# A change to a kernel

A Trainium2 kernel in Tile. Each change is traced through the code before it is run; then its result is given, and at the end why.

## The inputs

From the reference program:

~~~python
D_MODEL = 1024
BATCH = 1
SEQ = 128
DEPTH = 2
DEC_BATCH = 1
DEC_SEQ = 256
PAST_LEN = 128
GRID_W = 64
HEAD_DIM = 64
NA_HEADS = 4
GQA_Q_HEADS = 8
GQA_KV_HEADS = 2
MLSTM_HEADS = 4
NA_WIN_ROWS = 8
NA_WIN_COLS = 16
Q_BLOCK = 128
MLSTM_CHUNK = 64
ROPE_BASE = 10000.0
EPS = 1e-6
NEG = -1e30
NA_W = NA_HEADS * HEAD_DIM
GQA_QW = GQA_Q_HEADS * HEAD_DIM
GQA_KW = GQA_KV_HEADS * HEAD_DIM
ML_W = MLSTM_HEADS * HEAD_DIM
N_GATES = 4 * MLSTM_HEADS
MIX_WIDTH = NA_W + GQA_QW + ML_W
IN_SIZES = (NA_W, NA_W, NA_W, GQA_QW, GQA_KW, GQA_KW, ML_W, ML_W, ML_W, ML_W, N_GATES)
IN_WIDTH = 3 * NA_W + GQA_QW + 2 * GQA_KW + 4 * ML_W + N_GATES
FF_HIDDEN = ((8 * D_MODEL + 3 * 256 - 1) // (3 * 256)) * 256
kernel_name = 'hybrid_na_gqa_mlstm_diffusion_step'
_drawn_inputs = setup_inputs
def setup_inputs(seed: int = 0) -> dict:
    key = jax.random.key(seed)
    ks = jax.random.split(key, 20)
    nrm = lambda k, shape, s: jax.random.normal(k, shape, jnp.float32) * s
    gate_offset = jnp.array([0.0, 3.0, 0.0, 3.0], jnp.float32)[None, :, None]
    return {
        'x_prompt': nrm(ks[0], (BATCH, SEQ, D_MODEL), 1.0),
        'x_sample': nrm(ks[1], (DEC_BATCH, DEC_SEQ, D_MODEL), 1.0),
        'cache_na_kv': nrm(ks[2], (DEC_BATCH, DEPTH, 2, NA_HEADS, PAST_LEN, HEAD_DIM), 1.0),
        'cache_gqa_kv': nrm(ks[3], (DEC_BATCH, DEPTH, 2, GQA_KV_HEADS, PAST_LEN, HEAD_DIM), 1.0),
        'state_mlstm_C': nrm(ks[4], (DEC_BATCH, DEPTH, 2, MLSTM_HEADS, HEAD_DIM, HEAD_DIM), HEAD_DIM ** -0.5),
        'state_mlstm_n': nrm(ks[5], (DEC_BATCH, DEPTH, 2, MLSTM_HEADS, HEAD_DIM), 0.5),
        'state_mlstm_m': nrm(ks[6], (DEC_BATCH, DEPTH, 2, MLSTM_HEADS), 1.0),
        'c': nrm(ks[7], (DEC_BATCH, D_MODEL), 1.0),
        'c_ctx': nrm(ks[8], (D_MODEL,), 1.0),
        'w_in': nrm(ks[9], (DEPTH, D_MODEL, IN_WIDTH), D_MODEL ** -0.5),
        'b_gates': (nrm(ks[10], (DEPTH, 4, MLSTM_HEADS), 0.1) + gate_offset).reshape(DEPTH, N_GATES),
        'w_out': nrm(ks[11], (DEPTH, MIX_WIDTH, D_MODEL), MIX_WIDTH ** -0.5),
        'g_norm': 1.0 + nrm(ks[12], (DEPTH, 4, D_MODEL), 0.02),
        'g_qk': 1.0 + nrm(ks[13], (DEPTH, 2, HEAD_DIM), 0.02),
        'g_mlstm': 1.0 + nrm(ks[14], (DEPTH, ML_W), 0.02),
        'na_bias': nrm(ks[15], (DEPTH, NA_HEADS, 2 * NA_WIN_ROWS - 1, 2 * NA_WIN_COLS - 1), 0.02),
        'w_ada': nrm(ks[16], (DEPTH, D_MODEL, 6 * D_MODEL), 0.5 * D_MODEL ** -0.5),
        'b_ada': nrm(ks[17], (DEPTH, 6 * D_MODEL), 0.02),
        'w_gu': nrm(ks[18], (DEPTH, D_MODEL, 2 * FF_HIDDEN), D_MODEL ** -0.5),
        'w_down': nrm(ks[19], (DEPTH, FF_HIDDEN, D_MODEL), FF_HIDDEN ** -0.5),
    }
def setup_inputs(seed=0):
    import zlib
    import numpy as np
    out = dict(_drawn_inputs(seed))
    spreads = {}
    factors = {}
    for name, (base, spread) in spreads.items():
        noise = np.random.default_rng([zlib.crc32(name.encode()), seed]).standard_normal(out[name].shape)
        drawn = base * np.exp(spread * noise) if base else spread * noise
        out[name] = jnp.asarray(drawn.astype(out[name].dtype))
    for name, factor in factors.items():
        out[name] = (out[name] * factor).astype(out[name].dtype)
    return out
~~~

## The kernel

This version passes the check below. Parts that the changes do not touch are left out, as marked.

~~~python
import itertools
from contextlib import ExitStack
import concourse.bass as bass
import concourse.tile as tile
from concourse import mybir
from concourse._compat import with_exitstack
F32 = mybir.dt.float32
F32R = mybir.dt.float32r
BF16 = mybir.dt.bfloat16
AF = mybir.ActivationFunctionType
ALU = mybir.AluOpType
AX = mybir.AxisListType
PSUM = bass.MemoryType.PSUM
D = 1024
DEPTH = 2
# ... lines 16 to 20 left out
C_ID, C_SC, C_MNEG, C_COS, C_SIN, C_NID, C_SI, C_SF, C_FL, C_END = (
# ... lines 22 to 30 left out
):
    nc = tc.nc
    V, A, PE, G, SP = nc.vector, nc.scalar, nc.tensor, nc.gpsimd, nc.sync
    cp = ctx.enter_context(tc.tile_pool(name="cp", bufs=1))
    wp = ctx.enter_context(tc.tile_pool(name="wp", bufs=4))
    hp = ctx.enter_context(tc.tile_pool(name="hp", bufs=2))
    ap_ = ctx.enter_context(tc.tile_pool(name="ada", bufs=2))
    tp = ctx.enter_context(tc.tile_pool(name="tp", bufs=2))
    ov = ctx.enter_context(tc.tile_pool(name="ov", bufs=1))
    dp = ctx.enter_context(tc.tile_pool(name="dp", bufs=2, space=bass.MemoryType.DRAM))
    crow = tp.tile([16, 128], F32, tag="g2", name="crow", bufs=4)
# ... lines 42 to 44 left out
    SP.dma_start(cst[:, 0:C_MNEG], consts[:, 0:C_MNEG])
    x = cp.tile([128, 3, D], F32, name="x")
    for i in range(3):
        SP.dma_start(x[:, i], x_sample[0, (i - 1) * 128:i * 128] if i else x_prompt[0])
    ident = cst[:, C_ID:C_ID + 128]
    flip = cst[:, C_FL:C_FL + 128]
    A.preload_act_table_set(LNEXP)
    grow = tp.tile([64, 128], F32, tag="g2", name="grow", bufs=4)
# ... lines 53 to 60 stand in the diff
    scol = cp.tile([128, 8, 32], F32, name="scol")
# ... lines 62 to 71 stand in the diff
    Bmod = cp.tile([128, 2, 2, 2, 8], F32, name="Bmod")
    sg0 = tp.tile([16, 128], F32, tag="g2", name="sg0", bufs=4)
    A.activation(sg0, crow, AF.Exp, scale=-1.0)
    V.tensor_scalar(sg0, sg0, 1.0, None, ALU.add)
    V.reciprocal(sg0, sg0)
    V.tensor_tensor(crow, crow, sg0, ALU.mult)
    identr = cp.tile([128, 128], F32R, name="identr")
    nidr = cp.tile([64, 64], F32R, name="nidr")
    trir = cp.tile([128, 2, 128], F32R, name="trir")
    def mm3(out, wh, wl, xh, xl, start, stop):
        PE.matmul(out, lhsT=wh, rhs=xh, start=start, stop=False)
        PE.matmul(out, lhsT=wh, rhs=xl, start=False, stop=False)
        PE.matmul(out, lhsT=wl, rhs=xh, start=False, stop=stop)
    def split(raw, n=1024, dst=None):
        if dst:
            hi, lo = dst
        else:
            hi = wp.tile([128, 1024], F32R, tag="hi", name="hi")
            lo = wp.tile([128, 1024], F32R, tag="lo", name="lo")
        a = A.activation(hi[:, :n], raw, AF.Copy)
        v = V.tensor_tensor(lo[:, :n], raw, hi[:, :n].bitcast(F32), ALU.subtract)
        split.ins = [a.ins, v.ins]
        return hi, lo
    def raw_of(parts):
        raw = wp.tile([128, 1024], F32, tag="raw", name="raw", bufs=3)
        for dst, src in parts(raw):
            SP.dma_start(dst, src)
        return raw
    def w_parts(w, r0, nk, c0, nf):
        src = w[r0:r0 + nk * 128, c0:c0 + nf].rearrange("(k p) f -> p k f", p=128)
        return lambda raw: [(raw[:, :nk * nf].rearrange("p (k f) -> p k f", k=nk), src)]
    def load_k(w, r0, nk, c0, nf, dst=None):
# ... lines 104 to 106 left out
    def rstd_from(dst, ss, scale):
        A.activation(dst, ss, AF.Ln, bias=eps, scale=scale)
        A.activation(dst, dst, AF.Exp, scale=-0.5)
    Gt = {}
    class Ada:
        def __init__(self, steps, pp, ptag, pool=None):
            self.pp, self.ptag, self.pool, self.on_v = pp, ptag, pool, pool is not None
            self.chunks = [(*st, kk) for st in steps for kk in range(4)]
# ... lines 115 to 117 left out
        def issue(self, l, vec, half, kk):
            e0 = vec * D + half * 512
            if kk == 0 and vec in (2, 5):
                for n, src in enumerate((b_ada[l, e0:e0 + 512], g_norm[l, vec // 3 * 2 + 1, half * 512:half * 512 + 512])):
# ... lines 122 to 128 stand in the diff
                self.n += 1
                self.acc = self.pool[self.n % 2][:, 2048:3072].rearrange("p (s f) -> p s f", s=2)
            acc = self.acc
            for k2 in range(2):
                k = 2 * kk + k2
                for s in range(2):
                    if k == 0:
                        A.activation(acc[:, s], raw[:, k2], AF.Copy, scale=scol[:, k, s:s + 1])
                    else:
                        V.scalar_tensor_tensor(acc[:, s], raw[:, k2], scol[:, k, s:s + 1], acc[:, s],
                                               ALU.mult, ALU.add)
            if kk < 3:
                return
            self.later += [lambda: self.sum_v(l, vec, half, acc)]
        def sum_v(self, l, vec, half, acc):
# ... lines 144 to 150 stand in the diff
                V.tensor_tensor(rows, ps, gbn[:, half, 0], ALU.add)
                self.gate(l, vec, half, rows)
            else:
                V.tensor_copy(rows, ps)
                self.later.insert(0, lambda: self.cols(l, vec, half, rows))
        def gate(self, l, vec, half, acc):
            if half == 0:
                Gt[l, vec // 3 * 2 + 1] = ap_.tile([128, 2, D], F32, tag="G", name="G", bufs=1)
# ... lines 159 to 164 left out
        def mul_p(self, l, vec, half, kk, raw):
# ... lines 166 to 170 left out
            if kk == 0:
                self.acc = ap_.tile([128, 128], F32, tag="acc", name="acc", bufs=2)
            acc = self.acc
# ... lines 174 to 196 left out
        def tick(self, n=1):
            for _ in range(n):
                if self.chunks and len(self.pend) < 3:
                    self.issue(*self.chunks.pop(0))
                if self.later:
                    f = self.later.pop(0)
                    if f:
                        f()
                    if not self.on_v:
                        continue
                if self.pend and (len(self.pend) > 2 or not self.chunks):
                    (self.mul_v if self.on_v else self.mul_p)(*self.pend.pop(0))
        def finish(self):
            while self.chunks or self.pend or self.later:
                self.tick()
    def ada_start(pp):
        big = [hp.tile([128, 3, 4, 256], F32, tag=f"hT{a}", name=f"sraw{a}") for a in range(2)]
        more = ov.tile([128, 4, 4, 256], F32, tag="ov", name="sraw2")
        slots = [b[:, n] for b in big for n in range(3)] + [more[:, n] for n in range(4)]
        b1 = cp.tile([128, 8], F32, name="b1")
        V.tensor_scalar(b1, bcol[:, 0, 1], 1.0, None, ALU.add)
        def load_q(q):
            r = {}
            for h in range(2):
                for vec in range(2):
                    n = 4 * q + 2 * h + vec
                    raw = slots[n % 10]
                    e0 = vec * D + q * 256
# ... lines 225 to 238 left out
        def mod_cols(q, ps):
            cps = pp.tile([128, 512], F32, tag="b", name="scp")
            for vec in range(2):
                rows = ap_.tile([128, 128], F32, tag="acc", name="srows", bufs=2)
# ... lines 243 to 245 left out
            for n in range(2):
                f = 2 * q + n
                b, a = (cps[:, 4 * vec + 2 * n:4 * vec + 2 * n + 2] for vec in range(2))
                V.tensor_scalar(Bmod[:, 0, 0, :, f], b, bcol[:, 0, 0, f:f + 1], None, ALU.add)
                am = V.tensor_scalar(Amod[:, 0, 0, :, f], a, b1[:, f:f + 1], gcol[:, 0, 0, f:f + 1],
                                     ALU.add, ALU.mult)
# ... lines 252 to 260 stand in the diff
        A.activation(ss[:, 0:1], ss[:, 0:1], AF.Exp, scale=-0.5)
        return ss[:, 0:1]
    HALVES = (slice(0, 512), slice(512, 1024))
    def post(i, halves, dst, g):
        rs = sumsq_rstd(halves)
        for n, h in enumerate(halves):
            V.tensor_tensor(dst[:, HALVES[n]], h, g[:, min(i, 1), HALVES[n]], ALU.mult)
# ... lines 268 to 274 stand in the diff
            V.tensor_scalar(t[:, h], x[:, i, h], rs, None, ALU.mult)
        return t
    def norm_T(l, which, i, hT, t, kh, ps):
        s = 0 if i == 0 else 1
        u = tp.tile([128, 512], F32, tag="g2", name="xm", bufs=4)
# ... lines 280 to 282 left out
        for k4 in range(4):
            k = 4 * kh + k4
            dst = u[:, k4 * 128:(k4 + 1) * 128]
            src = ps[:, k4 * 128:(k4 + 1) * 128]
# ... lines 287 to 293 left out
    def new_hT():
        return [hp.tile([128, 8, 384], F32R, tag=f"hT{a}", name=f"hT{a}") for a in range(2)]
    def mixers(l, ma, mp, mn, pp, banks, h1T, steps, pairs, tails):
        ada = Ada(steps, pp, "sm")
        wl_in, wl_out = w_in[l], w_out[l]
        late, ctx_m = ExitStack(), ExitStack()
        def out_parts(ch, half):
            cs = HALVES[half]
            if ch in (0, 3):
                return w_parts(wl_out, 768 if ch == 0 else 0, 2, half * 512, 512)
            j0 = 2 * (ch - 1)
            def parts(raw):
                rv = raw.rearrange("p (k f) -> p k f", k=2)
                return [(rv[64 * w:64 * w + 64],
                         wl_out[256 + 256 * w + 64 * j0:256 + 256 * w + 64 * (j0 + 2), cs].rearrange(
                             "(j p) f -> p j f", p=64)) for w in range(2)]
            return parts
# ... lines 311 to 313 left out
        def gu_parts(kc):
            def parts(raw):
                rv = raw.rearrange("p (k g f) -> p k g f", k=2, g=2)
# ... lines 317 to 319 left out
        FEATS_M = (1536, 1664, 1792, 1920)
        FEATS_N = (256, 0, 384, 128)
        todo = tok_parts(768, 512)
# ... lines 323 to 345 stand in the diff
            ahead(n)
            return [t.rearrange("p (k f) -> p k f", k=nk) for t in w]
        def feat(sink):
            hi, lo = weights(8)
# ... lines 350 to 384 left out
                        u = tp.tile([128, 512], F32, tag="g2", name="xm", bufs=4)
# ... lines 386 to 395 left out
                xt = [norm_x(0), norm_x(1), norm_x(2, ma.tile([128, D], F32, tag="m4", name="xn2", bufs=3))]
# ... lines 397 to 415 left out
                tri = tp.tile([128, 256], F32, tag="g2", name="tri", bufs=4)
# ... lines 417 to 441 left out
        first = tok_first(2048)
# ... lines 443 to 445 left out
        share = ov.tile([128, 4096], F32, tag="ov", name="share")
        wg_raw = tp.tile([128, 8, 32], F32, tag="g2", name="wg_raw", bufs=4)
# ... lines 448 to 453 left out
        for i, ps in itertools.chain(pss, first):
# ... lines 455 to 465 left out
        m0 = mp.tile([64, 1], F32, name="m0")
# ... lines 467 to 472 left out
        for k2 in range(2):
            for n in range(2):
                for g in range(4):
                    k = 2 * g + k2
                    PE.matmul(gps[32 * g:32 * g + 32, :384], lhsT=wg_raw[:, k], rhs=h1T[n][:, k].bitcast(F32),
                              start=k2 == 0 and n == 0, stop=k2 == 1 and n == 1)
        grows = ma.tile([128, 384], F32, tag="m4", name="grows", bufs=3)
        A.activation(grows, gps[:, :384], AF.Identity, bias=bg)
        qTm = mn.tile([128, 2, 384], F32, tag="qT", name="qTm")
        kTm = mn.tile([128, 2, 512], F32, tag="kT", name="kTm")
        vg = mp.tile([128, 4, 128], F32, name="vg")
# ... lines 484 to 490 stand in the diff
        ropec = mp.tile([128, 2, 2, 64], F32, name="ropec")
        ropes = mp.tile([128, 2, 2, 64], F32, name="ropes")
        def gqk_ops():
            V.tensor_scalar(gqk[:, 0], gqk[:, 0], 0.125, None, ALU.mult)
            for q in range(2):
                V.tensor_tensor(ropec[:, q], COS, gqk[:, q].unsqueeze(1).broadcast_to([128, 2, 64]), ALU.mult)
# ... lines 497 to 502 left out
        def qk_norm(ps, nh, which, i):
            z = tp.tile([128, 8, 64], F32, tag="g2", name="z", bufs=4)
# ... lines 505 to 515 left out
            def square():
                st["t1"] = t1 = tp.tile([128, 8, 64], F32, tag="g2", name="t1", bufs=4)
# ... lines 518 to 542 left out
                t2 = tp.tile([128, 2, 512], F32, tag="t4", name="t2")[:, 0].rearrange("p (h d) -> p h d", h=8)
# ... lines 544 to 555 left out
        def to_T(srcs, dst):
            ps = pp.tile([128, 512], F32, tag="sm", name="tT")
            for b, src in enumerate(srcs):
                PE.transpose(ps[:, b * 128:(b + 1) * 128], src[:, 0:2].rearrange("p h d -> p (h d)"), ident)
            n = len(srcs)
            pv = ps[:, :n * 128]
            A.activation(dst, pv if len(dst.shape) == 2 else pv.rearrange("p (b t) -> p b t", b=n), AF.Copy)
# ... lines 563 to 574 left out
        def projections():
            yield from tok(512, lambda i, ps: qk_norm(ps, 8, 0, i))
            for j in range(2):
                yield from feat(copy_to(qTm[:, j]))
            for j in range(2):
                yield from feat(copy_to(kTm[:, j, 0:384], scale=0.125))
            yield from tok(256, k_sink)
            yield from tok(256, vn_sink)
            N["q"] = mn.tile([128, 2, 384], F32, tag="qT", name="qTn")
            N["k"] = mn.tile([128, 2, 512], F32, tag="kT", name="kTn")
# ... lines 585 to 590 stand in the diff
            hi, lo = w
            for k2 in range(2):
                k = 2 * ch + k2
                mm3(ps, mixT[0][:, k, tk], mixT[1][:, k, tk], hi[:, k2], lo[:, k2],
# ... lines 595 to 623 stand in the diff
                    jobs.pop(0)()
        run("fftf")
        sips = pp.tile([128, 2, 512], F32, tag="pt", name="sips")
        PE.matmul(sips[0:64, 0, :384], lhsT=cst[:, C_SI:C_SI + 64], rhs=grows, start=True, stop=True)
        PE.matmul(sips[0:64, 1, :384], lhsT=cst[:, C_SF:C_SF + 64], rhs=grows, start=True, stop=True)
        R1 = mp.tile([64, 384], F32, name="R1")
        R = mp.tile([64, 2, 384], F32, tag="R", name="R")
# ... lines 631 to 633 left out
        A.activation(R2, R2, AF.Exp, scale=-1.0)
        A.activation(R2, R2, AF.Ln, bias=ones[0:64, 0:1])
# ... lines 636 to 662 left out
        A.activation(R3, R3, AF.Exp, scale=-1.0)
        Rm = ma.tile([64, 256], F32, tag="m4", name="Rm", bufs=3)
        V.tensor_scalar(Rm, R1[:, 128:384], m0, None, ALU.subtract)
        Rw = ma.tile([64, 128], F32, tag="m4", name="Rw", bufs=3)
        A.activation(Rw, R2[:, 0:128], AF.Exp, bias=mend[:, 1:2])
        Craw = ma.tile([65, 8, 64], F32, tag="m4", name="Craw", bufs=3)
# ... lines 669 to 681 left out
        kps = pp.tile([128, 512], F32, tag="sm", name="kps")
        for j in range(2):
            PE.transpose(kps[:, j * 128:(j + 1) * 128], kTm[:, j, 0:128], ident)
        kml = mn.tile([128, 4, 64], F32, tag="ktok", name="kml")
        V.tensor_copy(kml, kps[:, 0:256].rearrange("p (h d) -> p h d", h=4))
        run("f")
        cps = pp.tile([128, 512], F32, tag="sm", name="cps")
# ... lines 689 to 694 left out
        Rh = mp.tile([64, 2, 384], F32R, tag="R", name="Rh")
        A.activation(Rh[:, 0], R1, AF.Copy)
        V.tensor_tensor(Rh[:, 1], R1, Rh[:, 0].bitcast(F32), ALU.subtract)
        units = [(j, dr) for j in range(2) for dr in range(2)]
# ... lines 699 to 733 left out
        hml = mn.tile([128, 3, 4, 64], F32, tag="n3", name="hml")
# ... lines 735 to 737 left out
            nd = pp.tile([128, 512], F32, tag="sm", name="nd")
# ... lines 739 to 760 left out
                ht = ma.tile([128, 3, 2, 64], F32, tag="m4", name="ht", bufs=3)
# ... lines 762 to 764 left out
        ctp = pp.tile([128, 512], F32, tag="sm", name="ctp")
# ... lines 766 to 770 left out
        for hd in range(2):
# ... lines 772 to 781 left out
        decq = ma.tile([128, 2, 2, 256], F32, tag="m4", name="decq", bufs=3)
# ... lines 783 to 788 left out
        kw = ma.tile([128, 2, 4, 64], F32, tag="m4", name="kw", bufs=3)
# ... lines 790 to 793 left out
        cop = pp.tile([128, 512], F32, tag="sm", name="cop")
# ... lines 795 to 798 left out
        Cout = tp.tile([65, 8, 64], F32, tag="t4", name="Cout")
# ... lines 800 to 802 left out
        A.activation(sigo, sigo, AF.Ln, bias=ones[:, 0:1])
        A.activation(sigo, sigo, AF.Exp, scale=-1.0)
# ... lines 805 to 810 left out
        run("sffss")
        m_sum(3)
        kcg = mn.tile([128, 2, 64], F32, tag="gk", name="kcg")
        G.dma_start(kcg, cache_gqa[0, l, 0].rearrange("h t d -> t h d"))
        sq = ma.tile([128, 12, 64], F32, tag="m4", name="sq", bufs=3)
        hm12 = hml.rearrange("p i h d -> p (i h) d")
        A.activation(sq, hm12, AF.Square)
        s12 = mp.tile([128, 12], F32, name="s12")
        V.tensor_reduce(s12, sq, AX.X, ALU.add)
        run("s" * len(jobs) + "ff")
        rstd_from(s12, s12, 1.0 / 64)
        to_T([heads.pop(("k", i)) for i in range(3)] + [kcg], kTg)
        run("ftf")
        V.tensor_tensor(hm12, hm12, s12.unsqueeze(2).broadcast_to([128, 12, 64]), ALU.mult)
        V.tensor_tensor(sigo, sigo, hml.rearrange("p i h d -> p i (h d)"), ALU.mult)
        class Unit:
            def __init__(self, blocks, nkb, vsrc, mix, bias=None):
                self.blocks, self.nkb, self.vsrc, self.mix, self.bias = blocks, nkb, vsrc, mix, bias
            def score(self):
                nu, nk = len(self.blocks), self.nkb * 128
                bias = self.bias() if self.bias else None
                sc = pp.tile([128, 2, 512], F32, tag="sc", name="sc")
                for u, (qT, kT) in enumerate(self.blocks):
                    qT, kT = qT(), kT()
                    for ch in range(2):
                        for hd in range(2):
                            pr = slice(64 * hd, 64 * hd + 64)
                            cc = 64 * ((ch + hd) % 2)
                            PE.matmul(sc[cc:cc + 64, hd, u * nk:(u + 1) * nk], lhsT=qT[pr, cc:cc + 64], rhs=kT[pr],
                                      start=True, stop=bias is None)
                if bias is not None:
                    for hd in range(2):
                        PE.matmul(sc[:, hd, 0:256], lhsT=flip, rhs=bias[:, hd], start=False, stop=True)
                self.nm = nm = mn.tile([128, 2, 2, 4], F32, name="nm", bufs=3)
                self.sv = sc[:, :, :nu * nk].rearrange("p h (u k) -> p h u k", u=nu)
                V.tensor_reduce(nm[:, 0, :, :nu], self.sv, AX.X, ALU.max, negate=True)
            def soft(self):
                nu, nk, nm = len(self.blocks), self.nkb * 128, self.nm
                self.P = P = tp.tile([128, 2, 512], F32, tag="t4", name="P")
                Pv = P[:, :, :nu * nk].rearrange("p h (u k) -> p h u k", u=nu)
                for hd in range(2):
                    for u in range(nu):
                        A.activation(Pv[:, hd, u], self.sv[:, hd, u], AF.Exp, bias=nm[:, 0, hd, u:u + 1],
                                     accum_out=nm[:, 1, hd, u:u + 1])
                V.reciprocal(nm[:, 1, :, :nu], nm[:, 1, :, :nu])
                if nu == 1:
                    for hd in range(2):
                        V.tensor_scalar(Pv[:, hd, 0], Pv[:, hd, 0], nm[:, 1, hd, 0:1], None, ALU.mult)
                else:
                    V.tensor_tensor(Pv, Pv, nm[:, 1, :, :nu].unsqueeze(3).broadcast_to([128, 2, nu, nk]), ALU.mult)
            def transpose(self):
                n = len(self.blocks) * self.nkb
                pt = pp.tile([128, 2, 512], F32, tag="pt", name="ptp")
                self.PT = tp.tile([128, 2, 512], F32, tag="t4", name="PT")
                for hd in range(2):
                    for b in range(n):
                        PE.transpose(pt[:, hd, b * 128:(b + 1) * 128], self.P[:, hd, b * 128:(b + 1) * 128], ident)
                A.activation(self.PT[:, :, :n * 128], pt[:, :, :n * 128], AF.Copy)
            def values(self):
                nu, nkb = len(self.blocks), self.nkb
                av = pp.tile([128, 512], F32, tag="sm", name="av")
                for u in range(nu):
                    for b in range(nkb):
                        for hd in range(2):
                            PE.matmul(av[64 * hd:64 * hd + 64, u * 128:(u + 1) * 128], lhsT=self.vsrc(u, b, hd),
                                      rhs=self.PT[:, hd, (u * nkb + b) * 128:(u * nkb + b + 1) * 128],
                                      start=b == 0, stop=b == nkb - 1)
                ks, tk = self.mix
                pv = av[:, 0:nu * 128]
                to_mix(pv if nu == 1 else pv.rearrange("p (j t) -> p j t", j=nu), ks, tk)
        def tile_slice(i):
# ... lines 882 to 889 stand in the diff
                        lambda u, b, hd: vn[:, 0, u * 128 + 64 * hd:u * 128 + 64 * hd + 64],
# ... lines 891 to 902 stand in the diff
            V.tensor_tensor(nbv, nbv, cst[:, C_MNEG:C_MNEG + 64].unsqueeze(1).broadcast_to([128, 12, 64]), ALU.add)
        for i in (1, 2):
            for j in range(2):
                n_units.append(Unit([(lambda j=j, i=i: N["q"][:, j, tile_slice(i)], lambda j=j: N["k"][:, j, 128:512])], 3,
                                    lambda u, b, hd, j=j: vn[:, 1 + b, j * 128 + 64 * hd:j * 128 + 64 * hd + 64],
                                    (6 + j, tile_slice(i)),
# ... lines 909 to 1014 stand in the diff
    def ffn(l, fa, fb, pp, steps, h2T, first, tail):
        NB = FF // 128
        ctx_l = ExitStack()
        spare = []
        ada = Ada(steps, pp, "gu", spare)
        fT = {}
        def gu_raw(b2):
            r = []
            if b2 == 1:
                spare.extend(hp.tile([128, 3072], F32, tag=f"hT{a}", name=f"spare{a}") for a in range(2))
            for g in range(2):
                if b2 % 2:
                    raw = spare[g][:, 0:2048].rearrange("p (k f) -> p k f", k=8)
                else:
                    raw = fb.tile([128, 8, 256], F32, tag="rgu", name="rgu", bufs=2)
                c0 = g * FF + b2 * 256
                SP.dma_start(raw, w_gu[l, :, c0:c0 + 256].rearrange("(k p) f -> p k f", p=128))
# ... lines 1032 to 1038 stand in the diff
            V.tensor_tensor(lo, rv, hi.bitcast(F32), ALU.subtract)
            return hi, lo
        def gmm(ps, w, a, e):
            for k in range(8):
                mm3(ps[:, a:e], w[0][:, k], w[1][:, k], h2T[0][:, k, a:e], h2T[1][:, k, a:e], k == 0, k == 7)
# ... lines 1044 to 1053 left out
        def gu_first():
            tm = [pp.tile([128, 512], F32, tag=f"facc{2 - n // 2}", name=f"gu{n}") for n in range(4)]
            t2 = pp.tile([128, 512], F32, tag="facc0", name="guT")
            w = [[t.rearrange("p (k f) -> p k f", k=2) for t in p] for p in first]
            raws = gu_raw(1)
# ... lines 1059 to 1091 left out
        def gu(b2, raws=None, ready=(), then=None):
# ... lines 1093 to 1104 left out
        def down_w(b, dst=None):
            return load_k(w_down[l], b * 128, 1, 0, 1024, dst)
        def down_mm(b, w, i, halves=(0, 1)):
# ... lines 1108 to 1114 left out
        facc = [[pp.tile([128, 512], F32, tag=f"facc{i}", name=f"facc{i}") for _ in range(2)] for i in range(3)]
        for b2 in range(1, NB // 2):
            gu(b2, *(started if b2 == 1 else ()))
            if b2 < NB // 2 - 1:
                for b in (2 * b2 - 2, 2 * b2 - 1):
                    w = down_w(b)
                    for i in range(3):
                        down_mm(b, w, i)
                    if b2 > 1:
                        with tc.issue_after(w[2]), tc.issue_after(w[3]):
                            ada.tick(2)
        ada.finish()
        last = range(NB - 4, NB)
        flat = [[t.rearrange("p k f -> p (k f)") for t in slots[n]] for n in range(2)]
        ws = [down_w(b, flat[n - 2] if n > 1 else None) for n, b in enumerate(last)]
        with tc.issue_after(fT["silu"]):
            lnexp = A.preload_act_table_set(LNEXP)
        tc.keep_in_program_order(lnexp)
        ctx_l.enter_context(tc.issue_after(lnexp.ins))
        more = l + 1 < DEPTH
        nh = new_hT() if more else None
        nw = [w_parts(w_in[l + 1], kc * 256, 2, 2048, 512) for kc in range(4)] if more else []
        pairs, tails, xn = [], [], {}
# ... lines 1138 to 1141 left out
        def down(i, halves=(0, 1), bs=range(4)):
# ... lines 1143 to 1182 left out
    class Pools:
        def __init__(self, pools, bufs):
            self.p, self.b = pools, bufs
        def tile(self, shape, dt, tag=None, name=None, bufs=None):
            tag = tag or name
            return self.p[tag].tile(shape, dt, tag=tag, name=name, bufs=bufs or self.b.get(tag, 1))
# ... lines 1189 to 1192 left out
        def mixed(self, stack):
            stack.close()
            for tag in ("sc", "sm", "pt"):
                self.p[tag] = stack.enter_context(
                    tc.tile_pool(name=f"p_{tag}", bufs=1, space=PSUM, reuse_waits="tile"))
    for l in range(DEPTH):
        with tc.tile_pool(name="ma", bufs=1, reuse_waits="tile") as ma, \
                tc.tile_pool(name="mb", bufs=1, reuse_waits="tile") as mb, \
                tc.tile_pool(name="mn", bufs=1, reuse_waits="tile") as mn, \
                tc.tile_pool(name="p_w", bufs=1, space=PSUM, reuse_waits="tile") as p_w, \
                ExitStack() as banks:
            pp = Pools({"w": p_w}, {"w": 3})
            pp.single(banks, 5)
            if l == 0:
                h1T, pairs, tails = new_hT(), [], []
            steps = [(l, v, h) for v in (3, 2, 4) for h in range(2)]
            if l == 0:
                ps = pp.tile([128, 512], F32, tag="b", name="cT")
                PE.transpose(ps[:, 0:16], crow, ident[0:16, 0:16])
                V.tensor_copy(scol[:, :, 0:2], ps[:, 0:16].rearrange("p (s k) -> p k s", s=2))
                ps = pp.tile([128, 512], F32, tag="b", name="cT2")
                PE.transpose(ps[:, 64:128], grow, ident[0:64, 0:64])
                PE.transpose(ps[:, 128:224], brow, ident[0:96, 0:96])
                V.tensor_copy(gcol, ps[:, 64:128].rearrange("p (l n k) -> p l n k", l=DEPTH, n=4))
                V.tensor_copy(bcol, ps[:, 128:224].rearrange("p (l n k) -> p l n k", l=DEPTH, n=6))
            h2 = mixers(l, ma, mb, mn, pp, banks, h1T, steps, pairs, tails)
        with tc.tile_pool(name="fa", bufs=1, reuse_waits="tile") as fa, \
                tc.tile_pool(name="fb", bufs=1, reuse_waits="tile") as fb, \
                tc.tile_pool(name="p_gu", bufs=1, space=PSUM, reuse_waits="tile") as p1, \
                tc.tile_pool(name="p_f0", bufs=1, space=PSUM, reuse_waits="tile") as p2, \
                tc.tile_pool(name="p_f1", bufs=1, space=PSUM, reuse_waits="tile") as p3, \
                tc.tile_pool(name="p_f2", bufs=1, space=PSUM, reuse_waits="tile") as p4:
            pp = Pools({"gu": p1, "facc0": p2, "facc1": p3, "facc2": p4}, {"gu": 2, "facc0": 2, "facc1": 2, "facc2": 2})
            steps = [(l, 5, 0), (l, 5, 1)]
            if l + 1 < DEPTH:
                steps += [(l + 1, v, h) for v in (0, 1) for h in range(2)]
            h1T, pairs, tails = ffn(l, fa, fb, pp, steps, *h2)
_INS = ['x_prompt', 'x_sample', 'cache_na_kv', 'cache_gqa_kv', 'state_mlstm_C', 'state_mlstm_n', 'state_mlstm_m',
        'c', 'c_ctx', 'w_in', 'b_gates', 'w_out', 'g_norm', 'g_qk', 'g_mlstm', 'na_bias', 'w_ada', 'b_ada',
        'w_gu', 'w_down']
_OUTS = [(1, 128, 1024), (1, 256, 1024), (1, 2, 2, 4, 128, 64), (1, 2, 2, 2, 128, 64), (1, 2, 2, 4, 64, 64),
         (1, 2, 2, 4, 64), (1, 2, 2, 4)]
# ... lines 1235 to 1266 left out
def kernel(**inputs):
# ... lines 1268 to 1275 left out
    for name, a in ins:
        arrays[f"in_{name}_dram"] = a
        args.append(nc.dram_tensor(f"in_{name}_dram", a.shape, _mybir.dt.from_np(a.dtype), kind="ExternalInput").ap())
# ... lines 1279 to 1284 left out
~~~

## The check

Each version is built for the chip and then run in the instruction-level simulator with its race detector on. The run must end, and the outputs must be finite and agree with the reference within bounds. A version can fail by a data race, a semaphore race, a deadlock, NaN or inf, wrong values, a read of memory that it has not written, or a refusal by the build. The simulator fills memory that was never written with NaN and refuses most reads of bytes that still belong to an earlier tile. Tile gives a tile its slot at its first write; tiles of one tag take their slots in the order in which the code first writes them, while other ready work may be reordered; a deadlock over slots is found when the kernel is built. The race detector takes semaphore waits and drains, with what follows from them, as order. Queue order serves between TensorE's matmuls and transposes, except in the row-tile case below; on another engine it does not order a compute instruction's write after an earlier compute instruction's read, whatever the distance. It also counts as data races, when nothing orders them, two engines on one PSUM bank and 32-partition quadrant, reads included; two matmuls from different row tiles of one tiling mode into one bank and quadrant; and two Pool instructions in which different Q7 cores both read or both write the same 16 partitions, the cores being counted from each operand's start partition. A wait on an engine's compute instruction covers its earlier compute instructions. Most reads of SBUF or PSUM bytes last written under another tensor's name are refused, padding included.

## Change 1, to the kernel above

~~~diff
--- before.py
+++ after.py
@@ -53,8 +53,8 @@
     A.dma_start(grow, g_norm.rearrange("l n (k p) -> (l n k) p", p=128))
     brow = tp.tile([96, 128], F32, tag="g2", name="brow", bufs=4)
     A.dma_start(brow, b_ada.rearrange("l (e p) -> (l e) p", p=128))
-    junk = cp.tile([128, 512], BF16, name="junk")
-    ones = cp.tile([128, 128], F32, name="ones")
+    junk = cp.tile([128, D], BF16, name="junk")
+    ones = cp.tile([128, 1], F32, name="ones")
     G.memset(ones, 1.0)
     eps = cp.tile([128, 1], F32, name="eps")
     G.memset(eps, EPS)
@@ -62,10 +62,9 @@
     V.memset(scol, 0.0)
     gbn = cp.tile([128, 2, 2, 128], F32, name="gbn")
     G.memset(gbn, 0.0)
-    pick = cp.tile([128, 2, 32], F32, name="pick")
+    pick = cp.tile([128, 33], F32, name="pick")
     V.memset(pick, 0.0)
-    for s in range(2):
-        V.memset(pick[:, s, s:s + 1], 1.0)
+    V.memset(pick[:, 1:2], 1.0)
     gcol = cp.tile([128, DEPTH, 4, 8], F32, name="gcol")
     bcol = cp.tile([128, DEPTH, 6, 8], F32, name="bcol")
     Amod = cp.tile([128, 2, 2, 2, 8], F32, name="Amod")
@@ -122,7 +121,7 @@
                     for s in range(2):
                         G.dma_start(gbn[s:128:32, half, n], src.rearrange("(g f) -> g f", g=4))
             raw = ap_.tile([128, 2, 512], F32, tag="araw", name="araw", bufs=3)
-            G.dma_start(raw, w_ada[l, kk * 256:(kk + 1) * 256, e0:e0 + 512].rearrange("(k p) f -> p k f", p=128))
+            SP.dma_start(raw, w_ada[l, kk * 256:(kk + 1) * 256, e0:e0 + 512].rearrange("(k p) f -> p k f", p=128))
             self.pend.append((l, vec, half, kk, raw))
         def mul_v(self, l, vec, half, kk, raw):
             if kk == 0:
@@ -144,7 +143,7 @@
             ps = self.ps("adap")[:, 0:128]
             for s in range(2):
                 for g in range(4):
-                    PE.matmul(ps[32 * g:32 * g + 32], lhsT=pick[:, s], rhs=acc[:, s, g * 128:(g + 1) * 128],
+                    PE.matmul(ps[32 * g:32 * g + 32], lhsT=pick[:, 1 - s:33 - s], rhs=acc[:, s, g * 128:(g + 1) * 128],
                               start=s == 0, stop=s == 1)
             rows = ap_.tile([128, 128], F32, tag="acc", name="acc", bufs=2)
             if vec in (2, 5):
@@ -252,9 +251,14 @@
             return am.ins
         return load_q, mod_sum, mod_cols
     def sumsq_rstd(halves):
+        if len(halves) == 1:
+            ss = tp.tile([128, 3], F32, name="ss", bufs=4)[:, 0:1]
+            A.activation(junk, halves[0], AF.Square, scale=1.0 / 32, accum_out=ss)
+            rstd_from(ss, ss, 1.0)
+            return ss
         ss = tp.tile([128, 3], F32, name="ss", bufs=4)
         for n, h in enumerate(halves):
-            A.activation(junk, h, AF.Square, scale=1.0 / 32, accum_out=ss[:, n:n + 1])
+            A.activation(junk[:, :512], h, AF.Square, scale=1.0 / 32, accum_out=ss[:, n:n + 1])
             if n == 0:
                 V.tensor_scalar(ss[:, 2:3], ss[:, 0:1], EPS, None, ALU.add)
         A.activation(ss[:, 0:1], ss[:, 1:2], AF.Ln, bias=ss[:, 2:3])
@@ -268,7 +272,7 @@
         for h in HALVES:
             V.scalar_tensor_tensor(x[:, i, h], dst[:, h], rs, x[:, i, h], ALU.mult, ALU.add)
     def norm_x(i, t=None):
-        rs = sumsq_rstd([x[:, i, h] for h in HALVES])
+        rs = sumsq_rstd([x[:, i]])
         if t is None:
             t = tp.tile([128, D], F32, tag="t4", name="xn")
         for h in HALVES:
@@ -323,23 +327,30 @@
         todo += [w_parts(wl_in, 0, 8, c0, 128) for c0 in FEATS_M]
         todo += tok_parts(1280, 256) + tok_parts(512, 256)
         todo += [w_parts(wl_in, 0, 8, c0, 128) for c0 in FEATS_N]
-        todo += [out_parts(ch, half) for half in range(2) for ch in range(3)]
-        todo += [out_parts(3, half) for half in range(2)]
+        first_out = [(out_parts(ch, half), 2 * half + ch // 3) for half in range(2) for ch in (0, 3)]
+        todo += first_out
+        todo += [out_parts(ch, half) for ch in (1, 2) for half in range(2)]
         todo += [gu_parts(kc) for kc in range(4)]
-        raws, ring = [], []
+        raws, spare, N = [], [], {}
         def ahead(n):
+            def start():
+                e = todo.pop(0)
+                e, slot = e if isinstance(e, tuple) else (e, 0)
+                raws.append((raw_of(e), slot))
             while len(pairs) < n and (raws or todo):
                 if not raws:
-                    raws.append(raw_of(todo.pop(0)))
-                if len(todo) + len(raws) in (3, 4):
-                    if not ring:
-                        ring.append(ov.tile([128, 4, 1024], F32R, tag="ov", name="ring"))
-                    r = 2 * (4 - len(todo) - len(raws))
-                    pairs.append(split(raws.pop(0), dst=(ring[0][:, r], ring[0][:, r + 1])))
-                else:
-                    pairs.append(split(raws.pop(0)))
+                    start()
+                if raws[0][1] and "done" not in N:
+                    break
+                raw, slot = raws.pop(0)
+                dst = None
+                if slot:
+                    if not spare:
+                        spare.extend(hp.tile([128, 3, 1024], F32R, tag=f"hT{a}", name=f"wT{a}") for a in range(2))
+                    dst = [t[:, slot - 1] for t in spare]
+                pairs.append(split(raw, dst=dst))
             while todo and len(raws) < 2:
-                raws.append(raw_of(todo.pop(0)))
+                start()
         def weights(nk, n=2):
             ahead(1)
             w = pairs.pop(0)
@@ -484,7 +495,6 @@
         vn = mn.tile([128, 4, 256], F32, name="vn")
         qTg = share[:, 1548:3084].rearrange("p (j t) -> p j t", j=4)
         kTg = share[:, 3084:3596]
-        N = {}
         heads = {}
         COS = cst[:, C_COS:C_COS + 128].rearrange("p (i d) -> p i d", i=2)
         SIN = cst[:, C_SIN:C_SIN + 128].rearrange("p (i d) -> p i d", i=2)
@@ -585,6 +595,7 @@
             for j in range(2):
                 yield from feat(copy_to(N["k"][:, j, 0:384]))
                 yield from feat(copy_to(N["q"][:, j], scale=0.125))
+            N["done"] = True
         oP, ws = [], {}
         def out_mm(ps, ch, i, w, first, last):
             tk = slice(i * 128, (i + 1) * 128)
@@ -595,29 +606,34 @@
                     first and k2 == 0, last and k2 == 1)
         def out_first():
             oP.extend(ma.tile([128, D], F32, tag="m4", name="oP", bufs=3) for _ in range(3))
-            for half in range(2):
-                ps = [pp.tile([128, 512], F32, tag="w", name="ops") for _ in range(3)]
-                for ch in range(3):
-                    w = weights(2)
-                    for i in range(3):
-                        out_mm(ps[i], ch, i, w, ch == 0, ch == 2)
-                        if ch == 2:
-                            A.activation(oP[i][:, HALVES[half]], ps[i], AF.Copy)
-                        yield
-        def out_second(i, half):
-            if not i:
-                ws[half] = weights(2, 1)
-            ps = pp.tile([128, 512], F32, tag="w", name="ops2")
-            out_mm(ps, 3, i, ws[half], True, True)
-            h = HALVES[half]
-            V.tensor_tensor(oP[i][:, h], ps, oP[i][:, h], ALU.add)
+            ps, w = {}, {}
+            for half, ch, i in [(0, 0, i) for i in range(3)] + [
+                    (half, ch, i) for i in range(3) for half, ch in ((0, 1), (1, 0), (1, 1))]:
+                if (half, ch) not in w:
+                    w[half, ch] = weights(2, 2)
+                if not ch:
+                    ps[half, i] = pp.tile([128, 512], F32, tag="w", name="ops")
+                out_mm(ps[half, i], 3 * ch, i, w[half, ch], not ch, bool(ch))
+                if ch:
+                    A.activation(oP[i][:, HALVES[half]], ps[half, i], AF.Copy)
+                yield
+        def out_second(i):
+            ps = [pp.tile([128, 512], F32, tag="w", name="ops2") for _ in range(2)]
+            for ch in (1, 2):
+                for half, h in enumerate(HALVES):
+                    if i == 0:
+                        ws[ch, half] = weights(2, min(2, 5 - 2 * ch - half))
+                    out_mm(ps[half], ch, i, ws[ch, half], ch == 1, ch == 2)
+                    if ch == 2:
+                        V.tensor_tensor(oP[i][:, h], ps[half], oP[i][:, h], ALU.add)
+                    yield
         work = itertools.chain(projections(), out_first())
         jobs = []
         done = [0]
         def run(plan):
             for c in plan:
                 if c == "f":
-                    next(work, None)
+                    next(work)
                 elif c == "t":
                     ada.tick()
                 elif c == "s" and jobs:
@@ -882,8 +898,8 @@
             return slice(i * 128, (i + 1) * 128)
         g_units = [Unit([(lambda j=j: qTg[:, j, 0:128], lambda: kTg[:, 0:128]) for j in range(4)], 1,
                         lambda u, b, hd: vg[:, 0, 64 * hd:64 * hd + 64], (slice(2, 6), slice(0, 128)))]
-        for j in range(4):
-            for i in (1, 2):
+        for i in (1, 2):
+            for j in range(4):
                 g_units.append(Unit([(lambda j=j, i=i: qTg[:, j, tile_slice(i)], lambda: kTg[:, 128:512])], 3,
                                     lambda u, b, hd: vg[:, 1 + b, 64 * hd:64 * hd + 64], (2 + j, tile_slice(i))))
         n_units = [Unit([(lambda j=j: N["q"][:, j, 0:128], lambda j=j: N["k"][:, j, 0:128]) for j in range(2)], 1,
@@ -891,12 +907,13 @@
                         (slice(6, 8), slice(0, 128)))]
         nbs = {}
         def load_bias(j):
-            nb = (mp if j else mn).tile([128, 2, 6, 64], F32, tag="R" if j else "n3", name="nb")
+            nb = (ma.tile([128, 2, 6, 64], F32, tag="m4", name="nb", bufs=3) if j else
+                  mp.tile([128, 2, 6, 64], F32, tag="R", name="nb"))
             for u in range(2):
                 for hd in range(2):
                     base = na_bias[l, 2 * j + hd]
                     src = bass.AP(base.tensor, base.offset + (5 - u) * 31 - 48, [[1, 64], [31, 6], [1, 64]])
-                    G.dma_start(nb[64 * u:64 * u + 64, hd], src)
+                    SP.dma_start(nb[64 * u:64 * u + 64, hd], src)
             nbs[j] = nb
         def mask_bias(j):
             nbv = nbs[j].rearrange("p h b c -> p (h b) c")
@@ -909,106 +926,99 @@
                                     lambda j=j, i=i: nbs[j][:, :, 4 - 2 * i:8 - 2 * i].rearrange("p h b c -> p h (b c)")))
         kcn = mn.tile([128, 4, 64], F32, tag="gk", name="kcn")
         G.dma_start(kcn, cache_na[0, l, 0].rearrange("h t d -> t h d"))
-        h2T = new_hT()
-        def norm1(i):
-            r = {}
-            def a():
-                r["rs"] = sumsq_rstd([oP[i][:, h] for h in HALVES])
-                for h in HALVES:
-                    V.tensor_tensor(oP[i][:, h], oP[i][:, h], Gt[l, 1][:, min(i, 1), h], ALU.mult)
-            def b():
-                for h in HALVES:
-                    V.scalar_tensor_tensor(x[:, i, h], oP[i][:, h], r["rs"], x[:, i, h], ALU.mult, ALU.add)
-            return [a, b]
+        h2T = []
         def tile_T(i, t, pool, tag, khs=(0, 1)):
+            if not h2T:
+                h2T.extend(new_hT())
             for kh in khs:
                 r = norm_T(l, 1, i, h2T, t, kh, pool.tile([128, 512], F32, tag=tag, name="trp"))
             return r
         for j in range(2):
             load_bias(j)
-        prev = g_units[0]
-        prev.score()
+        run("ftft")
         mps = pp.tile([128, 2, 512], F32, tag="pt", name="mps")
         for j in range(2):
             for i in range(3):
                 PE.transpose(mps[:, j, i * 128:(i + 1) * 128], sigo[:, i, j * 128:(j + 1) * 128], ident)
+        run("ft")
         to_mix(mps[:, :, 0:384], slice(0, 2), slice(0, 384))
-        run("t")
-        prev.soft()
-        run("fff")
-        for n, unit in enumerate(g_units[1:] + n_units[:1]):
-            unit.score()
-            prev.transpose()
-            if n < 6 or n == 8:
-                run("t")
-            elif n < 8:
-                j = n - 6
-                to_T([kcn[:, 2 * j:2 * j + 2]], N["k"][:, j, 384:512])
-            unit.soft()
-            run("f")
-            prev.values()
-            if n in (2, 3):
-                mask_bias(n - 2)
-            run("ft" if n % 2 else "")
+        run("f")
+        to_T([kcn[:, 0:2]], N["k"][:, 0, 384:512])
+        run("ftf")
+        to_T([kcn[:, 2:4]], N["k"][:, 1, 384:512])
+        run("ftftf")
+        units = [n_units[0], g_units[0], *n_units[1:], *g_units[1:]]
+        o = [out_second(i) for i in range(3)]
+        rs, xn = {}, {}
+        def step(c):
+            k, i = c[0], int(c[1])
+            if k == "b":
+                next(o[i])
+            elif k in "sq":
+                rs[i] = sumsq_rstd([oP[i] if k == "s" else x[:, i]])
+            elif k == "g":
+                V.tensor_tensor(oP[i], oP[i], Gt[l, 1][:, min(i, 1)], ALU.mult)
+            elif k == "x":
+                V.scalar_tensor_tensor(x[:, i], oP[i], rs[i], x[:, i], ALU.mult, ALU.add)
+            elif k == "y":
+                xn[i] = oP[i] if i < 2 else tp.tile([128, D], F32, tag="t4", name="xn")
+                V.tensor_scalar(xn[i], x[:, i], rs[i], None, ALU.mult)
+            elif k == "m":
+                mask_bias(i)
+            elif k == "A":
+                ahead(i)
+            elif k == "k":
+                keys_out()
+            elif k == "F":
+                ada.finish()
+            else:
+                tile_T(i, xn[i], pp, "w", (int(k),))
+        def play(plan):
+            for c in plan.split():
+                if c in "ft":
+                    run(c)
+                else:
+                    step(c)
+        def keys_out():
+            kps = pp.tile([128, 512], F32, tag="sm", name="kps")
+            for j in range(2):
+                PE.transpose(kps[:, j * 128:(j + 1) * 128], N["k"][:, j, 0:128], ident)
+            ko = mn.tile([128, 4, 64], F32, tag="ktok", name="ko")
+            A.activation(ko, kps[:, 0:256].rearrange("p (h d) -> p h d", h=4), AF.Copy)
+            G.dma_start(new_na[0, l, 0].rearrange("h t d -> t h d"), ko)
+        plans = (
+            ("", "t f f", "m0"),
+            ("t", "f", "m1"),
+            ("t", "f", ""),
+            ("t", "f", ""),
+            ("t", "f", "f k0"),
+            ("t", "b0", "b0"),
+            ("t", "b0", "b0"),
+            ("t", "f", "s0 g0 f"),
+            ("F0", "f", "x0 f"),
+            ("", "f", "q0 b1"),
+            ("", "b1", "b1 y0"),
+            ("", "b1", "00 s1"),
+            ("", "b2", "10 g1 x1"),
+            ("", "b2", "q1"),
+            ("", "y1 01", "11 A2 b2 b2 s2 g2 x2 A4 q2 y2"),
+        )
+        prev = None
+        for n, unit in enumerate(units + [None]):
+            if unit:
+                unit.score()
+            if prev:
+                prev.transpose()
+            play(plans[n][0])
+            if unit:
+                unit.soft()
+            play(plans[n][1])
+            if prev:
+                prev.values()
+            play(plans[n][2])
             prev = unit
-        u1, u2, u3, u4 = n_units[1:]
-        u1.score()
-        prev.transpose()
-        run("t")
-        u1.soft()
-        run("ff")
-        prev.values()
-        run("ftf")
-        kps = pp.tile([128, 512], F32, tag="sm", name="kps")
-        for j in range(2):
-            PE.transpose(kps[:, j * 128:(j + 1) * 128], N["k"][:, j, 0:128], ident)
-        ko = mn.tile([128, 4, 64], F32, tag="ktok", name="ko")
-        A.activation(ko, kps[:, 0:256].rearrange("p (h d) -> p h d", h=4), AF.Copy)
-        G.dma_start(new_na[0, l, 0].rearrange("h t d -> t h d"), ko)
-        run("ftf")
-        u2.score()
-        u1.transpose()
-        run("t")
-        u2.soft()
-        run("ff")
-        u1.values()
-        ahead(3)
-        run("ftf")
-        ahead(4)
-        ada.finish()
-        run("f")
-        n0, n1, n2 = (norm1(i) for i in range(3))
-        out_second(0, 0)
-        out_second(0, 1)
-        n0[0]()
-        u3.score()
-        u2.transpose()
-        n0[1]()
-        u3.soft()
-        ahead(3)
-        run("f")
-        u2.values()
-        t0 = norm_x(0, oP[0])
-        out_second(1, 0)
-        out_second(1, 1)
-        n1[0]()
-        u4.score()
-        u3.transpose()
-        n1[1]()
-        u4.soft()
-        tile_T(0, t0, pp, "w", (0,))
-        u3.values()
-        t1 = norm_x(1, oP[1])
-        u4.transpose()
-        tile_T(0, t0, pp, "w", (1,))
-        u4.values()
-        tile_T(1, t1, pp, "w")
-        for half in range(2):
-            out_second(2, half)
-        ahead(4)
-        n2[0]()
-        n2[1]()
-        t2 = norm_x(2)
+        t2 = xn[2]
+        assert next(work, None) is None and not jobs
         late.close()
         ctx_m.close()
         return h2T, pairs, lambda pool, tag: tile_T(2, t2, pool, tag)
@@ -1032,7 +1042,8 @@
                 r.append(raw)
             return r
         xring = fb.tile([128, 2, 8, 128], F32R, name="xring")
-        slots = [[t.rearrange("p (k f) -> p k f", k=8) for t in w] for w in first[:2]] + [(xring[:, 0], xring[:, 1])]
+        ring = ov.tile([128, 4, 8, 128], F32R, tag="ov", name="ring")
+        slots = [(ring[:, 0], ring[:, 1]), (ring[:, 2], ring[:, 3]), (xring[:, 0], xring[:, 1])]
         def gu_w(n, rv):
             hi, lo = slots[(n + 1) % 3]
             A.activation(hi, rv, AF.Copy)
~~~

### Trace

1. Hunks in order.
- a: `junk` [128,1024] BF16; `ones` [128,1].
- b: `pick` [128,33], column 1 set to one.
- c: `araw` loads move from Pool to SP.
- d: `sum_v` lhsT becomes `pick[:, 1 - s:33 - s]`.
- e, f: one-pass `sumsq_rstd`; `norm_x` uses it.
- g: `todo` reordered; three splits go to `wT0/wT1` (tags hT0/hT1, bufs 2), gated by `N["done"]`.
- h, i: `N` moves; the flag is set at the end of `projections`.
- j: new `out_first` and `out_second` (PSUM tag w, bufs 3; `oP` on m4); strict `next(work)`.
- k: `g_units` order.
- l: `nb` tags become R and m4; DMAs on SP.
- m: new schedule by `plans`; lazy `h2T`.
- n: ffn `ring` on tag ov.

2. Hunks a, b, d. For s=0 the slice is columns 1:33, with the one at local 0. For s=1 it is 0:32, with the one at local 1. Both equal the old `pick[:, s]`. The printed `ones` readers are `ones[0:64, 0:1]` and `ones[:, 0:1]`, which fit one column. Any other reader lies in lines left out.

3. Hunks e, f. Scale 1/32 squared gives sum/1024, and `rstd_from` adds `eps` as bias. The value is unchanged, and `junk` has the 1024 columns.

4. Hunk g. `first_out` slots are (ch0,half0)=0, (ch3,half0)=1, (ch0,half1)=2, (ch3,half1)=3, so `t[:, slot - 1]` runs 0..2 of three. The first `weights(2, 2)` comes after the flag. Its call order (0,0),(0,1),(1,0),(1,1) matches `todo`. `out_second(0)` asks ch1h0, ch1h1, ch2h0, ch2h1, also matching. Its n values are 2,2,1,0: the first pre-splits two pairs, the second adds ch2h1, and the last two add nothing. After that, `pairs` is empty. "A2" and "A4" split the four gu pairs, which take all four hi/lo slots. Pairs 3 and 4 take the ch2 slots, last read by "b2 b2", written before "A4". Pairs 1 and 2 take the ch1 slots, last read by the b2 of plans 12 and 13. The order is consistent.

5. hT tags. Live tiles are `h1T` and `wT`. `h2T` is first written at "00" (plan 11); `h1T` is finished after the projections, so its slot is free. ffn's `spare` then needs the `wT` slot, whose last reader is the final `out_first` matmul. Two slots suffice.

6. Count of "f". Old, from this point: 3 + 9 + 4, then 2+2+2+2+2+1+1 = 12, total 28, with exhausted calls tolerated. New: pre-plan 2+1+1+2+3 = 9; plans 2,1,1,1,2,0,0,2,2,1 = 12; total 21. `out_first` yields 12 (3+9), which matches the 12 in the plans, if the 9 are the remaining projection yields. The old total was 18 for `out_first` plus one spare or not: 28−18 = 10, against 9 here. The old `next(work, None)` allowed one call past the end, so 9 or 10 remain. The yields of `feat` and `tok` are left out, so the number cannot be fixed. With 10, the assertion `next(work, None) is None` still holds, since bare yields give None, but the last chunk would be traced late. With 9 the alignment is exact, and the trace continues on it.

7. Alignment with 9. Plan 0: `n_units[0].score()` reads `N["q"]` and `N["k"]`, all written. The f's cover (0,0,0),(0,0,1) in plan 0 and (0,0,2) in plan 1; chunk 0 needs mixT k 0,1, written by `to_mix(mps…)`. Plan 2's f is (half0, ch3, i0), needing k 6,7 for tile 0, from `units[0].values()` in iteration 1. Plan 3 is (1,0,0). Plan 4 is (1,1,0), then (0,1,1), which needs k 6 and 7 for tile 1. Units 2 and 3 are (i1,j0) and (i1,j1), valued in iterations 3 and 4; the third slot follows `prev.values()`. The read is covered. Plan 7 is (1,0,1),(1,1,1); plan 8 is (0,1,2),(1,0,2); plan 9 is (1,1,2). Unit 5's values come in iteration 6, in time. This exact fit supports 9.

8. PSUM tag w, three slots. After plan 1, ps[0,0..2] are open. Plan 2 closes ps[0,0], so (1,0) takes its slot and closes in plan 4; (0,1) also closes there. In plan 5, ps[0,2] stays open and `out_second(0)` takes two slots, closing both in plan 6. Plan 7 opens and closes (1,1). Plan 8 closes (0,2). Plan 9 closes (1,2), then b1 opens half 0; plan 10 opens half 1 and closes half 0; plan 11 closes half 1. "00" uses and frees one slot. b2 holds two slots from plan 13, and "01" and "11" rotate through the third. The count never exceeds three.

9. `out_second` inputs. ch1 needs k 2,3 and ch2 needs k 4,5. Tile 0 comes from `units[1]` (iteration 2). Tile 1 comes from units 6–9, valued in iterations 7–10. The b1 in plan 9's third slot (ch1) needs units 6 and 7, done. The ch2 step in plan 10's third slot follows unit 9's values. Tile 2 comes from units 10–13, valued in 11–14. The b2 in plan 12's second slot runs before `prev.values()` of iteration 12, where prev is unit 11 (i=2, j=1), writing k=3 for tile 2. That b2 is ch1, half 0: `out_mm` loops k = 2, 3 over `mixT[0][:, k, tk]` with tk = 256:384. k=3 of tile 2 is therefore traced as a read before its write. Is the index right? The units are 0 n0, 1 g0, 2–5 n, 6–9 i=1, 10–13 i=2, and 14 None, which makes 15 plans. Iteration n values unit n−1, so iteration 12 values unit 11, between slots 1 and 2. Plan 12 is `("", "b2", "10 g1 x1")`: counting 0 m0, 1 m1, 2, 3, 4 k0, 5 b0, 6 b0, 7 s0, 8 F0, 9 q0, 10 y0, 11 "00 s1", 12 "b2". The b2 is in slot 1, ahead of the write.

10. What do those bytes hold? `mixT[:, 3, 256:384]` has no earlier writer in this layer: `to_mix` writes k 0:2 for all tokens, `g_units[0]` writes k 2:6 for 0:128 only, and the n units write k 6,7. Tile orders by program order, so the later write waits on the read and the matmul reads first on every schedule. The allocation of `mixT` is left out. If it is a fresh tile, the bytes are unwritten or an earlier tile's. `share` holds qTg and kTg only in columns 1548:3596, too little for mixT at 2×3072 columns. The simulator refuses bytes of an earlier tile and fills unwritten bytes with NaN. The b2 in plan 13 reads after the write, and plan 14's ch2 steps follow unit 13.

11. Check against tile 1 for the same slip. Plan 9's b1 needs unit 7, valued in iteration 8, so it is safe; only tile 2 is early.

12. Remaining places. The m4 tag has three slots: `nb1` is last read at unit 5's score (iteration 5). `oP[0]` is first written in plan 2, `oP[1]` in plan 4 and `oP[2]` in plan 8, so at most three are live. "m0" and "m1" precede units 2 and 3. `Gt[l, 1]` at "g0" (plan 7) depends on tick progress in left-out lines. The ffn `ring` follows `share` on ov after the last score.

13. Weighing. The early read of `mixT` k=3, tokens 256:384, in plan 12 is certain on every schedule in layer 0. The build risks of steps 6 and 12 are only possible. The forecast is a refused read of memory not yet written for this tile, with NaN as the second possibility.

Verdict before the run: it reads memory that it has not written, or goes out of bounds (chance of passing: 4 in 100).

### Result

The version read memory that it had not written, or went out of bounds.

~~~text
RuntimeError: Attempt to read data for sbuf tensor hT0_591 (id: 81) accessed memory that's potentially conflicting with
  - sraw0_141 (line 212, id: 27)
~~~

## Trying a fix

Step 9 found it: the `b2` of plan 12 precedes `prev.values()`. `hT0_591`, likely `mixT[0]`, occupies a slot of tag `hT0` where `sraw0_141` wrote last. A repair must place that `b2` after unit 11's values; every other printed `out_second` or `out_first` step follows its inputs.

~~~diff
--- before.py
+++ after.py
@@ -1000,5 +1000,5 @@
             ("", "b1", "b1 y0"),
             ("", "b1", "00 s1"),
-            ("", "b2", "10 g1 x1"),
+            ("", "", "b2 10 g1 x1"),
             ("", "b2", "q1"),
             ("", "y1 01", "11 A2 b2 b2 s2 g2 x2 A4 q2 y2"),
~~~

Unit 11 writes k=3 of tile 2 before ch 1, half 0 reads it. The four `b2` steps, the weight order and the order of first writes on tag `w` stay the same, so no slot total changes. What remains open is what the first fault may have hidden: `g0` in plan 7 needs both halves of `Gt[l, 1]`, and the count of nine projection steps rests on left-out lines. Both weigh moderately. Chance of passing: 80 in 100.

The patched version passed the check.

The run confirms that moving the `b2` behind `prev.values()` is enough to pass; the patched version was not run on a chip. It cures the fault and adds no other order. It gives up the `out_second` work between unit 12's `soft()` and unit 11's `values()`, and keeps the rest of the change. "likely `mixT[0]`" was a guess at a left-out line. The printed plans show no other early read to mend.

## Why change 1 failed

The rule comes from the code: a `b` step may read only `mixT` blocks whose `values()` is already traced. Before the change, `for j in range(4)` was the outer loop of `g_units`, so the k=2 and k=3 blocks of all tokens were written before chunk 1 was multiplied.

A chip would be harmed too (not run): the matmul would fold stale bytes into columns 0:512 of `oP[2]`, the product for tokens 256:384, and the norm taken over its rows would carry them further.

The trace in hindsight. The forecast was right. Step 9 decided it.

Step 4, "the first pre-splits two pairs", is false: the `weights(2, 2)` calls of `out_first` had already split both ch1 pairs, so this call adds one, ch2 half 0.

Step 5, "Live tiles are `h1T` and `wT`", is likely false: the message puts the tile read on tag hT0. Then `wT` follows `h1T`, `h2T` follows `wT`, and ffn's `spare` takes the slot of `mixT`, not that of `wT` as the step says.

Steps 2, 6, 10 and 12 rested on left-out lines. The pass of the patched version bears out the 9 of step 6: with 8, the strict `next(work)` would run out; with 10, the last `b2` of plan 14 would read the second half of `oP[2]` in its `V.tensor_tensor` before `out_first` wrote it. But the bound of "9 or 10" in step 6 does not follow: the old `next(work, None)` tolerated any number of calls past the end, not one. It also clears the build risks and the `Gt[l, 1]` question of step 12. The message settles step 10: the bytes were an earlier tile's.

To carry over. When producer units are reordered and consumer steps are interleaved by a hand-written plan, map each consumer step to the blocks it reads. Check that the producing call is traced earlier, counting the slot within the iteration as well as the iteration.
